# Output projection of the mixer split into three row groups with a reordered step schedule, and single-pass column sums in the convolution layer norm

A Trainium2 kernel in Tile, reviewed for correctness before it was run.

## The reference

~~~python
import jax, jax.numpy as jnp
from jax import lax
import numpy as np
D_MODEL = 1024
BATCH = 1
SEQ = 512
DEPTH = 2
DEC_BATCH = 8
DEC_SEQ = 1
PAST_LEN = 1024
PAGE_SIZE = 128
RET_HEADS = 4
RET_DK = 64
RET_DV = 128
RET_CHUNK = 128
ATT_HEADS = 4
KV_HEADS = 2
HEAD_DIM = 64
WINDOW = 128
ATT_BLOCK = 128
CONV_CH = 256
CONV_K = 31
FFN_DIM = 2816
EPS = 1e-6
NEG_INF = -1e30
SPLITS = (RET_HEADS * RET_DK, RET_HEADS * RET_DK, RET_HEADS * RET_DV, RET_HEADS * RET_DV,
          ATT_HEADS * HEAD_DIM, KV_HEADS * HEAD_DIM, KV_HEADS * HEAD_DIM, 2 * CONV_CH)
IN_DIM = sum(SPLITS)
MIX_DIM = RET_HEADS * RET_DV + ATT_HEADS * HEAD_DIM + CONV_CH
kernel_name = 'hymba_style_retention_swa_conformer_step'
def rms_norm(x, g):
    xf = x.astype(jnp.float32)
    y = xf * lax.rsqrt(jnp.mean(xf * xf, axis=-1, keepdims=True) + EPS)
    return (y * g.astype(jnp.float32)).astype(x.dtype)
def layer_norm(x, g, b):
    xf = x.astype(jnp.float32)
    mu = jnp.mean(xf, axis=-1, keepdims=True)
    var = jnp.mean(jnp.square(xf - mu), axis=-1, keepdims=True)
    y = (xf - mu) * lax.rsqrt(var + EPS) * g.astype(jnp.float32) + b.astype(jnp.float32)
    return y.astype(x.dtype)
def swiglu_ffn(x, wg, wu, wd):
    return (jax.nn.silu(x @ wg) * (x @ wu)) @ wd
def retention_log_decay():
    return jnp.log1p(-jnp.exp2(-5.0 - jnp.arange(RET_HEADS, dtype=jnp.float32)))
def alibi_slopes():
    return jnp.exp2(-8.0 * (jnp.arange(ATT_HEADS, dtype=jnp.float32) + 1.0) / ATT_HEADS)
def retention(q, k, v, s0):
    B, L = q.shape[:2]
    c = RET_CHUNK if L % RET_CHUNK == 0 else L
    n = L // c
    lg = retention_log_decay()
    pos = jnp.arange(c, dtype=jnp.float32)
    diff = pos[:, None] - pos[None, :]
    inner_decay = jnp.where(diff >= 0, jnp.exp(lg[:, None, None] * jnp.maximum(diff, 0.0)), 0.0)
    q_decay = jnp.exp(lg[:, None] * (pos + 1.0))
    k_decay = jnp.exp(lg[:, None] * (c - 1.0 - pos))
    chunk_decay = jnp.exp(lg * c)
    def to_chunks(t):
        return t.astype(jnp.float32).reshape(B, n, c, RET_HEADS, t.shape[-1]).transpose(1, 0, 3, 2, 4)
    qc = to_chunks(q)
    kc = to_chunks(k * (RET_DK ** -0.5))
    vc = to_chunks(v)
    def step(s, inp):
        qi, ki, vi = inp
        a = jnp.einsum('bhid,bhjd->bhij', qi, ki) * inner_decay
        o = (jnp.einsum('bhij,bhjv->bhiv', a, vi)
             + jnp.einsum('bhid,bhdv->bhiv', qi, s) * q_decay[:, :, None])
        s = s * chunk_decay[:, None, None] + jnp.einsum('bhjd,bhjv->bhdv', ki * k_decay[:, :, None], vi)
        return s, o
    s_final, o = lax.scan(step, s0.astype(jnp.float32), (qc, kc, vc))
    o = o.transpose(1, 0, 3, 2, 4).reshape(B, L, RET_HEADS, RET_DV)
    return o, s_final
def swa_attention(q, k, v, k_buf, v_buf, sinks, base_pos):
    B, L = q.shape[:2]
    P = k_buf.shape[1]
    G = ATT_HEADS // KV_HEADS
    k_all = jnp.concatenate([k_buf.astype(k.dtype), k], axis=1)
    v_all = jnp.concatenate([v_buf.astype(v.dtype), v], axis=1)
    bq = ATT_BLOCK if L % ATT_BLOCK == 0 else L
    nb = L // bq
    kidx = jnp.arange(nb)[:, None] * bq + jnp.arange(bq + P)[None, :]
    kb = jnp.take(k_all, kidx, axis=1)
    vb = jnp.take(v_all, kidx, axis=1)
    qb = q.reshape(B, nb, bq, KV_HEADS, G, HEAD_DIM)
    s = jnp.einsum('bnqhgd,bnshd->bnhgqs', qb, kb).astype(jnp.float32)
    qpos = base_pos + jnp.arange(L).reshape(nb, bq)
    kpos = base_pos - P + kidx
    dist = qpos[:, :, None] - kpos[:, None, :]
    valid = (dist >= 0) & (dist < WINDOW) & (kpos[:, None, :] >= 0)
    slopes = alibi_slopes().reshape(KV_HEADS, G)
    bias = -slopes[None, :, :, None, None] * dist[:, None, None].astype(jnp.float32)
    s = jnp.where(valid[:, None, None], s + bias, NEG_INF)
    sink = jnp.broadcast_to(sinks.astype(jnp.float32).reshape(KV_HEADS, G)[None, None, :, :, None, None],
                            s.shape[:-1] + (1,))
    p = jax.nn.softmax(jnp.concatenate([s, sink], axis=-1), axis=-1)[..., :-1]
    o = jnp.einsum('bnhgqs,bnshd->bnqhgd', p.astype(v.dtype), vb).reshape(B, L, ATT_HEADS * HEAD_DIM)
    return o, k_all[:, -WINDOW:], v_all[:, -WINDOW:]
def conformer_conv(a, gate, buf, w, b, ln_g, ln_b, pw):
    u = a * jax.nn.sigmoid(gate)
    u_all = jnp.concatenate([buf.astype(u.dtype), u], axis=1)
    y = lax.conv_general_dilated(u_all, w[:, None, :].astype(u.dtype), (1,), 'VALID',
                                 dimension_numbers=('NWC', 'WIO', 'NWC'),
                                 feature_group_count=CONV_CH) + b
    y = jax.nn.silu(layer_norm(y, ln_g, ln_b))
    return y @ pw, u_all[:, -(CONV_K - 1):]
def layer(x, ret_s, k_buf, v_buf, conv_buf, base_pos, p):
    B, L, _ = x.shape
    x = x + 0.5 * swiglu_ffn(rms_norm(x, p['ffn1_norm']), p['ffn1_wg'], p['ffn1_wu'], p['ffn1_wd'])
    h = rms_norm(x, p['mix_norm'])
    z = h @ p['w_in']
    rq, rk, rv, rg, aq, ak, av, cu = jnp.split(z, np.cumsum(SPLITS)[:-1].tolist(), axis=-1)
    o_r, ret_new = retention(rq.reshape(B, L, RET_HEADS, RET_DK), rk.reshape(B, L, RET_HEADS, RET_DK),
                             rv.reshape(B, L, RET_HEADS, RET_DV), ret_s)
    o_r = rms_norm(o_r, p['ret_norm_g']).astype(x.dtype).reshape(B, L, RET_HEADS * RET_DV) * jax.nn.silu(rg)
    q = rms_norm(aq.reshape(B, L, ATT_HEADS, HEAD_DIM), p['q_norm_g']) * (HEAD_DIM ** -0.5)
    k = rms_norm(ak.reshape(B, L, KV_HEADS, HEAD_DIM), p['k_norm_g'])
    v = av.reshape(B, L, KV_HEADS, HEAD_DIM)
    o_a, k_new, v_new = swa_attention(q, k, v, k_buf, v_buf, p['sinks'], base_pos)
    ca, cg = jnp.split(cu, 2, axis=-1)
    o_c, conv_new = conformer_conv(ca, cg, conv_buf, p['conv_w'], p['conv_b'], p['conv_ln_g'],
                                   p['conv_ln_b'], p['conv_pw'])
    y = jnp.concatenate([o_r, o_a.astype(x.dtype), o_c.astype(x.dtype)], axis=-1) @ p['w_out']
    x = x + y
    x = x + 0.5 * swiglu_ffn(rms_norm(x, p['ffn2_norm']), p['ffn2_wg'], p['ffn2_wu'], p['ffn2_wd'])
    return x, ret_new, k_new, v_new, conv_new
def setup_inputs(seed: int = 0) -> dict:
    key = jax.random.key(seed)
    ks = iter(jax.random.split(key, 32))
    f32 = jnp.float32
    def nrm(shape, scale):
        return jax.random.normal(next(ks), shape, f32) * scale
    def gain(shape):
        return 1.0 + nrm(shape, 0.1)
    swa_buf = min(WINDOW, PAST_LEN)
    return {
        'x_prompt': nrm((BATCH, SEQ, D_MODEL), 1.0),
        'x_sample': nrm((DEC_BATCH, DEC_SEQ, D_MODEL), 1.0),
        'state_ret': nrm((DEPTH, DEC_BATCH, RET_HEADS, RET_DK, RET_DV), 0.5),
        'cache_k_win': nrm((DEPTH, DEC_BATCH, swa_buf, KV_HEADS, HEAD_DIM), 1.0),
        'cache_v_win': nrm((DEPTH, DEC_BATCH, swa_buf, KV_HEADS, HEAD_DIM), 1.0),
        'state_conv': nrm((DEPTH, DEC_BATCH, CONV_K - 1, CONV_CH), 0.5),
        'ffn1_norm': gain((DEPTH, D_MODEL)),
        'ffn1_wg': nrm((DEPTH, D_MODEL, FFN_DIM), D_MODEL ** -0.5),
        'ffn1_wu': nrm((DEPTH, D_MODEL, FFN_DIM), D_MODEL ** -0.5),
        'ffn1_wd': nrm((DEPTH, FFN_DIM, D_MODEL), FFN_DIM ** -0.5),
        'mix_norm': gain((DEPTH, D_MODEL)),
        'w_in': nrm((DEPTH, D_MODEL, IN_DIM), D_MODEL ** -0.5),
        'ret_norm_g': gain((DEPTH, RET_HEADS, RET_DV)),
        'q_norm_g': gain((DEPTH, HEAD_DIM)),
        'k_norm_g': gain((DEPTH, HEAD_DIM)),
        'sinks': nrm((DEPTH, ATT_HEADS), 0.5),
        'conv_w': nrm((DEPTH, CONV_K, CONV_CH), CONV_K ** -0.5),
        'conv_b': nrm((DEPTH, CONV_CH), 0.02),
        'conv_ln_g': gain((DEPTH, CONV_CH)),
        'conv_ln_b': nrm((DEPTH, CONV_CH), 0.02),
        'conv_pw': nrm((DEPTH, CONV_CH, CONV_CH), CONV_CH ** -0.5),
        'w_out': nrm((DEPTH, MIX_DIM, D_MODEL), MIX_DIM ** -0.5),
        'ffn2_norm': gain((DEPTH, D_MODEL)),
        'ffn2_wg': nrm((DEPTH, D_MODEL, FFN_DIM), D_MODEL ** -0.5),
        'ffn2_wu': nrm((DEPTH, D_MODEL, FFN_DIM), D_MODEL ** -0.5),
        'ffn2_wd': nrm((DEPTH, FFN_DIM, D_MODEL), FFN_DIM ** -0.5),
    }
def reference(x_prompt, x_sample, state_ret, cache_k_win, cache_v_win, state_conv,
              ffn1_norm, ffn1_wg, ffn1_wu, ffn1_wd, mix_norm, w_in, ret_norm_g, q_norm_g, k_norm_g,
              sinks, conv_w, conv_b, conv_ln_g, conv_ln_b, conv_pw, w_out,
              ffn2_norm, ffn2_wg, ffn2_wu, ffn2_wd):
    B = x_prompt.shape[0]
    dt = x_prompt.dtype
    hp, hs = x_prompt, x_sample
    ret_p, ret_s, kp, ks_, vp, vs, cp, cs = [], [], [], [], [], [], [], []
    for l in range(DEPTH):
        p = dict(ffn1_norm=ffn1_norm[l], ffn1_wg=ffn1_wg[l], ffn1_wu=ffn1_wu[l], ffn1_wd=ffn1_wd[l],
                 mix_norm=mix_norm[l], w_in=w_in[l], ret_norm_g=ret_norm_g[l], q_norm_g=q_norm_g[l],
                 k_norm_g=k_norm_g[l], sinks=sinks[l], conv_w=conv_w[l], conv_b=conv_b[l],
                 conv_ln_g=conv_ln_g[l], conv_ln_b=conv_ln_b[l], conv_pw=conv_pw[l], w_out=w_out[l],
                 ffn2_norm=ffn2_norm[l], ffn2_wg=ffn2_wg[l], ffn2_wu=ffn2_wu[l], ffn2_wd=ffn2_wd[l])
        hp, r1, k1, v1, c1 = layer(
            hp,
            jnp.zeros((B, RET_HEADS, RET_DK, RET_DV), jnp.float32),
            jnp.zeros((B, WINDOW, KV_HEADS, HEAD_DIM), dt),
            jnp.zeros((B, WINDOW, KV_HEADS, HEAD_DIM), dt),
            jnp.zeros((B, CONV_K - 1, CONV_CH), dt),
            0, p)
        hs, r2, k2, v2, c2 = layer(hs, state_ret[l], cache_k_win[l], cache_v_win[l], state_conv[l],
                                   PAST_LEN, p)
        ret_p.append(r1); ret_s.append(r2)
        kp.append(k1); ks_.append(k2)
        vp.append(v1); vs.append(v2)
        cp.append(c1); cs.append(c2)
    return (hp, hs, jnp.stack(ret_p), jnp.stack(ret_s), jnp.stack(kp), jnp.stack(ks_),
            jnp.stack(vp), jnp.stack(vs), jnp.stack(cp), jnp.stack(cs))
_drawn_inputs = setup_inputs
def setup_inputs(seed=0):
    import zlib
    import numpy as np
    out = dict(_drawn_inputs(seed))
    spreads = {}
    factors = {'q_norm_g': 3.873, 'sinks': 8.0, 'conv_b': 3.648, 'conv_ln_b': 7.222}
    for name, (base, spread) in spreads.items():
        noise = np.random.default_rng([zlib.crc32(name.encode()), seed]).standard_normal(out[name].shape)
        drawn = base * np.exp(spread * noise) if base else spread * noise
        out[name] = __import__('jax').numpy.asarray(drawn.astype(out[name].dtype))
    for name, factor in factors.items():
        out[name] = (out[name] * factor).astype(out[name].dtype)
    return out
~~~

## The kernel before

This version passed the check below.

Parts that the change does not touch are left out, as marked.

~~~python
import math
from contextlib import ExitStack
import numpy as np
import concourse.bass as bass
import concourse.tile as tile
from concourse import mybir
from concourse._compat import with_exitstack
F32 = mybir.dt.float32
F32R = mybir.dt.float32r
AF = mybir.ActivationFunctionType
ALU = mybir.AluOpType
AX = mybir.AxisListType
DEPTH, D, SEQ, NB = 2, 1024, 512, 8
KD = D // 128
NT = SEQ + NB
HN = NT // 2
FFN = 2816
NF = FFN // 128
PAIRED = (5, 6, 7, 9, 10, 11, 13, 14, 15, 17, 18, 20, 21)
GROUPS = ((0, 8, True), (8, 16, True), (16, 22, False))
JP = 4
CK = 31
EPS = 1e-6
UNIT = 2 * NT
CT = 8
PC = JP * 128
PRODUCTS = ("a11", "s1", "s2", "a12", "s3", "s4", "a22")
LNEXP, SILU = "natural_log_exp_and_others", "silu_and_others"
P_OFF, P_COLS = {}, 0
for _n, _w in (
    ("ffn1_norm", KD), ("mix_norm", KD), ("ffn2_norm", KD), ("ret_g", 4), ("q_g", 1), ("k_g", 1),
    ("sinks", 4), ("sink32", 1), ("conv_w", 2 * CK), ("conv_b", 2), ("ln_g", 2), ("ln_b", 2),
):
    P_OFF[_n] = P_COLS
    P_COLS += _w
C_OFF, C_COLS = {}, 0
for _n, _w in (
    ("ident", 128), ("kdec", 4), ("cd", 2), ("gs", 2), ("bias", 1024), ("decT", 512), ("qdec", 256), ("bias32", 128),
    ("blk64", 128),
):
    C_OFF[_n] = C_COLS
    C_COLS += _w
C_MIX = C_OFF["bias"]
def shape_constants():
    c = np.zeros((128, C_COLS), np.float64)
    def put(name, a):
        a = np.asarray(a, np.float64)
        a = a.reshape(a.shape[0], -1)
        c[: a.shape[0], C_OFF[name] : C_OFF[name] + a.shape[1]] = a
    h = np.arange(4)
    lg = np.log1p(-np.exp2(-5.0 - h))
    slope = np.exp2(-2.0 * (h + 1.0))
    p = np.arange(128)
    put("ident", np.eye(128))
    j, i = p[:, None, None], p[None, None, :]
    put("decT", np.where(i >= j, 0.125 * np.exp(-lg[None, [0, 2, 1, 3], None] * (j + 1)), 0.0))
    head = 2 * np.arange(2)[None, :] + (p // 64)[:, None]
    put("qdec", np.exp(lg[head][:, :, None] * (i + 1)))
    put("kdec", 0.125 * np.exp(lg[None, :] * (127 - p[:, None])))
    put("cd", np.exp(lg[head] * 128))
    put("gs", np.exp(lg[head]))
    dist = p[:, None, None] + 128 - np.arange(256)[None, None, :]
    put("bias", np.where((dist >= 0) & (dist < 128), -slope[None, :, None] * dist, -1e30))
    r = np.arange(32)
    put("bias32", -slope[r // 8][:, None] * ((128 - p) % 128)[None, :])
    put("blk64", ((p // 64)[:, None] == (p // 64)[None, :]) / 64.0)
    return c.astype(np.float32)
ORDER = """
CG0 al nrm h nrm pw l nrm pw h nrm l nrm CG0 rd RK0 CG0 CA0 h RK0 l CA1 CA0 h CG0 t l t t t CG1 t h t l t t t t CA1 t
RV1 h CG1 t CG1 l t t t t RV2 h t t RV1 l t t t t RV3 t RV1 h t RV2 l t t t t t RK1 h l t RV3 RV2 t ts ts RV1 RK1 t h
l RV2 RV1 RK1 RK1 RV2 RQ0 RK1 CG1 t t t t RQ0 t t h t l t t t t RQ1 RV3 RV0 h RQ1 qr l t t t t t RG0 t h t RV0 l t t t
RG0 t t RV0 AQ0 h t RG0 l t t t t AQ1 h AQ0 l t t RV0 h RV3 AQ1 RV3 RV0 t ri2 t AQ1 rv ri0 rv AQ1 RK0 cv ri0 AQ0 AQ0
rl AK0 AQ1 cv ri2 AQ1 rs0 cv RK0 rs0 AQ1 l h rs1 AV0 l rs1 AK0 AK0 RG1 h AK0 AV0 l AV0 rm RG1 h RG1 l AQ0 rm rm cv AQ0
RG2 AQ0 cv qs cv RG3 h RG2 cv l RG2 cv h RG3 AV0 RG3 cv AV0 RK0 kv cv kv cv kv AK0 l AK0 ri2 AK0 AK0 ri0 ri2 s1 ri0 n0
n2 s1 n1 n0 n3 s0 n3 n2 s0 n0 n1 n0 s3 s1 g0 n2 s1 n1 n2 g0 s1 n1 g2 n3 g1 s1 g1 g0 n3 g3 s0 s1 sa s2 g2 s3 g1 g3 s3
s1 s1 g2 g3 s0 s0 s1 sa a0 s3 s3 s2 a1 sa a0 s2 sa a2 a1 h s2 s2 l s3 a2 a3 s3 sa s3 a3 h sa s0 l s3 sa s0 s3 s0 sa s0
s2 a4 s0 s2 a5 a4 a6 a5 sa h s2 a6 a7 s2 s2 b0 l h l b1 b0 b0 b1 b0 b0 b2 h b0 b1 b1 b2 b1 b2 b1 b2 b3 l b4 h b3 b3 l
b2 b3 b5 b4 b3 b2 b4 b3 b4 b6 h b5 b5 l b4 b5 b7 a7 b6 b5 b4 b5 b6 b6 b7 b6 b7 b6 b7 b7 b7
""".split()
START = "x0 h0 x1 s0 s1 h1 x2 x3 s2 h2 x4 s3 x5 s4 h3 x6 s5 x7 s6 s7 c2".split()
OUT = dict(a=("R0", "R1", "R2", "R3"), b=("A0", "A1", "C0", "C1"))
def ffn_steps():
    steps = [("hidden", f) for f in range(NF)]
    for n, g in reversed(list(enumerate(GROUPS))):
        steps.insert(min(g[1] + 1, NF), ("down", n))
    return steps
def ffn_tiles(first, gate, up):
    return [(o, k) for k in range(KD) for o in (gate, up)] if first else [(o, k) for o in (gate, up) for k in range(KD)]
def streams():
    w_in = [n for i, n in enumerate(ORDER) if len(n) == 3 and n[:2].isupper() and n not in ORDER[:i]]
    w_out = [(r, int(n[1])) for i, n in enumerate(ORDER) if n[0] in OUT and n[1:].isdigit() and n not in ORDER[:i] for r in OUT[n[0]]]
    return w_in, w_out
MIX_CHUNKS = (len(streams()[0]) * KD + len(streams()[1])) // CT
RAW = 4
@with_exitstack
def step_kernel(ctx: ExitStack, tc: tile.TileContext, io: dict):
    nc = tc.nc
    def pool(name, bufs, **kw):
        return ctx.enter_context(tc.tile_pool(name=name, bufs=bufs, **kw))
    const = pool("const", 1)
    wraw = pool("wraw", RAW)
    wspl = pool("wspl", 3)
    units = pool("units", 22)
    work = pool("work", 6)
    small = pool("small", 1)
    psum = pool("psum", 4, space=bass.MemoryType.PSUM)
    dram = pool("dram", 2, space=bass.MemoryType.DRAM)
    x = const.tile([128, KD, NT], F32, name="x")
    xh = const.tile([128, KD, NT], F32R, name="xh")
    xl = const.tile([128, KD, NT], F32R, name="xl")
    acc = const.tile([128, NT], F32, name="acc")
    R = const.tile([128, NT], F32, name="R")
    Rd = const.tile([128, 2, NT], F32, name="Rd")
    par = const.tile([128, DEPTH, P_COLS], F32, name="par")
    cc = const.tile([128, C_MIX], F32, name="cc")
    mixc = []
    epst = const.tile([128, 1], F32, name="epst")
    ones = {}
    def cst(name, *shape):
        n = int(np.prod(shape))
        c = C_OFF[name]
        if c < C_MIX:
            a = cc[:, c : c + n]
        else:
            c -= C_MIX
            a = mixc[c // 1024][:, c % 1024 : c % 1024 + n]
        if len(shape) == 2:
            a = a.rearrange("p (a b) -> p a b", a=shape[0])
        return a
    def prm(l, name, i=0, n=1):
        o = P_OFF[name] + i
        return par[:, l, o : o + n]
    ident = cst("ident", 128)
    def v2(t):
        return t.rearrange("p (a b) -> p a b", a=2)
    def unit(dt=F32):
        return units.tile([128, UNIT], dt, tag="m", name="m")
    def load_mix_constants():
        mixc[:] = [unit() for _ in range(2)]
        for t, a in zip(mixc, io["cm"]):
            nc.gpsimd.dma_start(t[:, :1024], a)
    def wt(name, n=NT, dt=F32, bufs=None):
        return work.tile([128, n], dt, tag="t", name=name)
    def ptile():
        return psum.tile([128, 2, 512], F32, tag="o", name="o")
    NCH = io["w"].shape[0]
    seq, slot = [], [0]
    def add_chunks(n):
        for _ in range(n):
            seq.append(("chunk", chunk[0]))
            slot.append(slot[-1] + 2)
# ... lines 152 to 176 left out
    def load(dma=True):
        while loaded[0] < NCH and (loaded[0] < RAW or loaded[0] - RAW in done):
            i = loaded[0]
            loaded[0] += 1
            raw[i] = wraw.tile([128, CT * 128], F32, tag="w", name="w")
            if dma:
                nc.sync.dma_start(raw[i], io["w"][i])
    def sums(u):
# ... lines 185 to 191 left out
        (a21, a11), (a22, a12) = ((raw[j][:, :PC], raw[j][:, PC:]) for j in (i, i + 1))
        if name == "s1":
            nc.vector.tensor_add(Rd[:, 0, :PC], a21, a22)
        elif name == "s2":
            nc.vector.tensor_sub(a21, a21, a11)
            nc.vector.tensor_add(Rd[:, 1, :PC], a21, a22)
        elif name == "s4":
            nc.vector.tensor_sub(Rd[:, 0, :PC], a12, Rd[:, 1, :PC])
    def source(u):
# ... lines 201 to 203 left out
        if name[0] == "a":
            return dict(a11=raw[i][:, PC:], a12=raw[i + 1][:, PC:], a22=raw[i + 1][:, :PC])[name]
        return raw[i][:, :PC] if name == "s3" else Rd[:, int(name == "s2"), :PC]
    def parts_of(u):
        tag = ("wh", "wl")
        if seq[u][0] == "chunk":
            return tuple(wspl.tile([128, CT * 128], F32R, tag=t, name=t) for t in tag)
        t = tag[slot[u] % 2]
        w = wspl.tile([128, CT * 128], F32R, tag=t, name=t)
# ... lines 213 to 222 left out
    def split_lo(n=9):
        for u in pending[:n]:
            h, lo = spl[u]
            nc.vector.tensor_sub(lo, source(u), h.bitcast(F32))
            name, i = seq[u]
            if name in ("chunk", "s3", "a22"):
                done.add(i + (name == "a22"))
                load()
# ... lines 231 to 274 left out
    def split(h, lo, src):
        nc.scalar.copy(h, src)
        nc.vector.tensor_sub(lo, src, h.bitcast(F32))
    def colsum(o, w, parts):
        for i, v in enumerate(parts):
            for s in range(2):
# ... lines 281 to 287 left out
    def rsqrt(out, o):
        m = o[:, :, :HN]
        y0, t = wt("y0"), wt("nt")
        table(LNEXP)
        nc.scalar.activation(v2(y0), m, AF.Ln, bias=epst)
# ... lines 293 to 297 left out
    def prep(l, gain, k):
# ... lines 299 to 304 left out
        yield
        s = acc if k == 0 else wt("sq")
        nc.scalar.activation(s, x[:, k], AF.Square)
        yield
# ... lines 309 to 311 left out
    def norm():
        ah, al = wt("ah", dt=F32R), wt("al", dt=F32R)
        nc.scalar.copy(ah, acc)
        yield
        nc.vector.tensor_sub(al, acc, ah.bitcast(F32))
        yield
        o = ptile()
        colsum(o, ones[1024], (ah, al))
        yield
        yield from rsqrt(R, o)
# ... lines 322 to 339 left out
    def hidden(norm, first):
# ... lines 341 to 345 left out
        if first:
            run(norm)
        t, u = wt("t"), wt("u")
        nc.vector.tensor_mul(v2(t), og[:, :, :HN], v2(R))
        nc.vector.tensor_mul(v2(u), ou[:, :, :HN], v2(R))
# ... lines 351 to 358 left out
    MEET = dict(a11=(0, 0), a12=(0, 1), s4=(0, 2), s2=(1, 0), s1=(1, 1), a22=(1, 2), s3=(1, 3))
    def meet(b, t):
        return {n: (b, t)[i][c] for n, (i, c) in MEET.items()}
    def halves(h, lo):
        return [tuple(z[:, i * HN : (i + 1) * HN] for z in (h, lo)) for i in range(4)]
# ... lines 364 to 373 left out
    def input_sums(l, name, j, xs):
# ... lines 375 to 377 left out
        xs.append(meet(b, halves(th, tl)))
        xg = wt("xg"), wt("xg")
        for t, k in zip(xg, (e, o)):
            nc.scalar.activation(t, x[:, k], AF.Copy, scale=prm(l, name, k))
# ... lines 382 to 404 left out
    def seven(blocks, late, last, early=None):
# ... lines 406 to 409 left out
        advance()
        product("s1", m5, blocks, True)
        if early:
            early(m5)
        advance()
        product("s2", c22, blocks, False)
        nc.scalar.copy(c12, c22)
        advance()
        product("a12", c11, blocks, False)
        advance()
        product("s3", c22, blocks, False)
        nc.scalar.copy(c21, c22)
        advance()
# ... lines 423 to 437 left out
    def pair_hidden(blocks):
        t, u, v = wt("t"), wt("u"), wt("v")[:, :HN]
        def late(c12, c22, m5):
            for d, c in ((t, c12), (u, c22)):
# ... lines 442 to 482 left out
    def mix(l, after):
        ret, att, conv = {}, {}, {}
        rk = small.tile([128, 20], F32, tag="rt", name="rt")
        rt, kdr = rk[:, :4], rk[:, 4:].rearrange("p (c h) -> p c h", c=4)
        su = small.tile([128, 80], F32, tag="su", name="su")
        vs, ks = su[:, :32].rearrange("p (h b) -> p h b", h=4), su[:, 32:48].rearrange("p (a b) -> p a b", a=2)
        qs = su[:, 48:80].rearrange("p (a b e) -> p a b e", a=2, e=2)
        nc.gpsimd.memset(qs, 0.0)
        pw = (const.tile([128, 512], F32R, tag="pwh", name="pwh"), const.tile([128, 512], F32R, tag="pwl", name="pwl"))
        pwr = wt("pwr")[:, :512]
        nc.sync.dma_start(pwr, io["pw"][l])
        def two(t):
# ... lines 495 to 507 left out
        def pw_split():
            if l == 0:
                nc.vector.tensor_copy(ones[64], cst("blk64", 128))
            nc.scalar.copy(pw[0], pwr)
            yield
# ... lines 513 to 516 left out
                nc.vector.tensor_mul(
                    Rd[:, a, :SEQ].rearrange("p (c t) -> p c t", c=4), R[:, :SEQ].rearrange("p (c t) -> p c t", c=4),
                    cst("qdec", 2, 128)[:, a].unsqueeze(1).to_broadcast([128, 4, 128]),
                )
                nc.vector.tensor_copy(Rd[:, a, SEQ:], R[:, SEQ:])
            yield
        def token_scales():
            o = ptile()
            for c in range(4):
                nc.tensor.transpose(
                    o[:, 0, 32 * c : 32 * c + 32], R[:32, c * 128 : (c + 1) * 128], ident[:32, :32]
                )
            yield
            nc.vector.tensor_copy(rt, o[:, 0, :128].rearrange("p (c r) -> p c r", c=4)[:, :, 0])
            nc.vector.tensor_mul(
                kdr, rt.unsqueeze(2).to_broadcast([128, 4, 4]), cst("kdec", 4).unsqueeze(1).to_broadcast([128, 4, 4])
            )
            yield
        def conv_a(c):
            o = in_tile()
            yield
            if c == 0:
                conv["y"] = two(unit())
            u = unit()
            ub = u[:, : 30 + SEQ]
            flat = u[:, 30 + SEQ : 30 + SEQ + NB * CK]
            us = flat.rearrange("p (b t) -> p b t", b=NB)
            nc.gpsimd.memset(ub[:, :30], 0.0)
            nc.sync.dma_start(flat, io["s_conv"][l, c])
            a = wt("ca")
            nc.vector.scalar_tensor_tensor(v2(a), o[:, :, :HN], 0.5, v2(R), op0=ALU.mult, op1=ALU.mult)
            conv[c] = a, ub, us, flat
            yield
        def conv_g(c):
            o = in_tile()
            yield
            g = wt("cg")
            nc.vector.tensor_mul(v2(g), o[:, :, :HN], v2(R))
            yield
            table(SILU)
            nc.scalar.activation(g, g, AF.Tanh, scale=0.5)
            yield
            a, ub, us, flat = conv[c]
            nc.vector.scalar_tensor_tensor(ub[:, 30:], g[:, :SEQ], 1.0, a[:, :SEQ], op0=ALU.add, op1=ALU.mult)
            nc.vector.scalar_tensor_tensor(us[:, :, 30], g[:, SEQ:], 1.0, a[:, SEQ:], op0=ALU.add, op1=ALU.mult)
            nc.gpsimd.dma_start(io["o_convp"][l, c], ub[:, SEQ:])
            nc.gpsimd.dma_start(io["o_convs"][l, c], flat)
            yield
        def conv_taps():
            for c in range(2):
                y = conv["y"][:, c]
                ub, us = conv[c][1:3]
                bias = prm(l, "conv_b", c)
                for j in range(CK):
                    w = prm(l, "conv_w", c * CK + j)
                    if j == 0:
                        nc.vector.tensor_scalar(y[:, :SEQ], ub[:, :SEQ], w, bias, op0=ALU.mult, op1=ALU.add)
                    else:
                        nc.vector.scalar_tensor_tensor(
                            y[:, :SEQ], ub[:, j : j + SEQ], w, y[:, :SEQ], op0=ALU.mult, op1=ALU.add
                        )
                    yield
                t = wt("cs")[:, : NB * CK].rearrange("p (b t) -> p b t", b=NB)
                w = prm(l, "conv_w", c * CK, CK).unsqueeze(1).to_broadcast([128, NB, CK])
                nc.vector.tensor_mul(t, us, w)
                nc.vector.reduce_sum(y[:, SEQ:], t, axis=AX.X)
                nc.vector.tensor_scalar(y[:, SEQ:], y[:, SEQ:], bias, None, op0=ALU.add)
                yield
        def conv_rest():
            y = conv["y"]
            o = ptile()
            colsum(o, ones[256], [y[:, 0], y[:, 1]])
            yield
            yc = two(unit())
            for c in range(2):
                nc.vector.tensor_sub(v2(yc[:, c]), v2(y[:, c]), o[:, :, :HN])
            yield
            nc.scalar.activation(y, yc, AF.Square)
            yield
            o = ptile()
            colsum(o, ones[256], [y[:, 0], y[:, 1]])
            yield
            r = wt("lnr")
            yield from rsqrt(r, o)
            for c in range(2):
                nc.vector.tensor_mul(y[:, c], yc[:, c], r)
            yield
            hi, lo = two(unit(F32R)), two(unit(F32R))
            table(SILU)
            for c in range(2):
                nc.scalar.activation(
                    y[:, c], y[:, c], AF.Silu, scale=prm(l, "ln_g", c), bias=prm(l, "ln_b", c)
                )
                nc.scalar.copy(hi[:, c], y[:, c])
            yield
            for c in range(2):
                nc.vector.tensor_sub(lo[:, c], y[:, c], hi[:, c].bitcast(F32))
            yield
            os = []
            for m in range(2):
                o = ptile()
                os.append(o)
                for k in range(2):
                    s = slice(k * 256 + m * 128, k * 256 + m * 128 + 128)
                    mm3(o, (pw[0][:, s], pw[1][:, s]), hi[:, k], lo[:, k], k == 0, k == 1)
            yield
            hl = two(unit(F32R)), two(unit(F32R))
            for m, o in enumerate(os):
                nc.scalar.copy(v2(hl[0][:, m]), o[:, :, :HN])
            yield
            for m, o in enumerate(os):
                nc.vector.tensor_sub(v2(hl[1][:, m]), o[:, :, :HN], v2(hl[0][:, m]).bitcast(F32))
            conv["o"] = hl
            yield
        def att_load():
            for n in "kv":
                att[n + "flat"] = t = unit()[:, :1024]
                att[n + "new"] = t.rearrange("p (b j) -> p b j", b=NB)
                nc.sync.dma_start(t, io["c_" + n][l])
            m = att["m"] = unit()
            att["vtk"] = m[:, :512].rearrange("p (c d) -> p c d", c=4)
            nc.gpsimd.memset(m[:, 512:768], 0.0)
            yield
        def att_qk(g):
            o = in_tile()
            yield
            a = wt("az")
            nc.vector.tensor_mul(v2(a), o[:, :, :HN], v2(R))
            yield
            s, hl = wt("asq"), two(unit(F32R))
            nc.scalar.activation(s, a, AF.Square)
            nc.scalar.copy(hl[:, 0], s)
            yield
            nc.vector.tensor_sub(hl[:, 1], s, hl[:, 0].bitcast(F32))
            yield
            o = ptile()
            colsum(o, ones[64], (hl[:, 0], hl[:, 1]))
            yield
            r = wt("ar")
            yield from rsqrt(r, o)
            if g is not None:
                q = get(att, "q", lambda: two(unit()))[:, g]
                nc.vector.scalar_tensor_tensor(q, a, qg8[:, l : l + 1], r, op0=ALU.mult, op1=ALU.mult)
                yield
                return
            kT = att["k"] = unit()[:, :NT]
            nc.vector.scalar_tensor_tensor(kT, a, prm(l, "k_g"), r, op0=ALU.mult, op1=ALU.mult)
            yield
            nc.scalar.copy(att["knew"][:, :, 0], kT[:, SEQ:])
            nc.gpsimd.dma_start(io["o_kp"][l], kT[:, SEQ - 128 : SEQ])
            nc.gpsimd.dma_start(io["o_ks"][l], att["kflat"])
            yield
        def att_v():
# ... lines 670 to 685 left out
            vs = small.tile([NB, 128], F32, tag="vs", name="vs")
# ... lines 687 to 696 left out
        def att_prompt(n):
            nh = 1 if n == 0 else 2
            nk, c0 = 128 * nh, max(n - 1, 0)
            st = small.tile([128, 16], F32, tag=f"st{n % 2}", name="st")
            ng, den, es = (st[:, 4 * i : 4 * i + 4] for i in range(3))
            o = ptile()
            sc = o.rearrange("p a (b s) -> p (a b) s", b=2)
            for h in range(4):
                v, g = h // 2, h % 2
                s = slice(64 * v, 64 * v + 64)
                nc.tensor.matmul(
                    sc[:, h, :nk], lhsT=att["q"][s, g, n * 128 : (n + 1) * 128],
                    rhs=att["k"][s, c0 * 128 : c0 * 128 + nk], start=True, stop=True,
                )
            yield
            P = unit()[:, : 4 * nk].rearrange("p (h s) -> p h s", h=4)
# ... lines 713 to 737 left out
            PT = unit()
# ... lines 739 to 741 left out
            for g in range(2):
                for v in range(2):
                    for s in range(nh):
                        i = (2 * v + g) * nh + s
                        nc.tensor.matmul(
                            o[64 * v : 64 * v + 64, 0, g * 128 : (g + 1) * 128],
                            lhsT=att["vtk"][:, c0 + s, 64 * v : 64 * v + 64], rhs=PT[:, i * 128 : (i + 1) * 128],
                            start=s == 0, stop=s == nh - 1,
                        )
# ... lines 751 to 764 left out
        def att_sample():
            st = small.tile([32, 4], F32, tag="st32", name="st32")
            ng, den, es = (st[:, i : i + 1] for i in range(3))
            p32 = small.tile([32, 128], F32, tag="p32", name="p32")
# ... lines 769 to 826 left out
        def ret_v(h):
            o = in_tile()
            yield
            vT = wt("vT")
            nc.scalar.copy(v2(vT), o[:, :, :HN])
            yield
# ... lines 833 to 845 left out
        def ret_vs():
# ... lines 847 to 849 left out
            vst = small.tile([32, 128], F32, tag="p32", name="vst")
            nc.scalar.copy(vst, o[:32, 0, :128])
            sc = ret["sc"] = dram.tile([32, 128], F32, tag="sc", name="sc")
            nc.gpsimd.dma_start(sc, vst)
            yield
        def ret_load():
            ret["sflat"] = [unit()[:, :1024] for _ in range(2)]
            ret["s0"] = [t.rearrange("p (b v) -> p b v", b=NB) for t in ret["sflat"]]
            ret["vb"] = [unit()[:, :1024].rearrange("p (b v) -> p b v", b=NB) for _ in range(2)]
            for a in range(2):
# ... lines 860 to 866 left out
        def ret_state(a):
            s0, vb = ret["s0"][a], ret["vb"][a]
            kb = ks[:, a].unsqueeze(2).to_broadcast([128, NB, 128])
            nc.vector.scalar_tensor_tensor(vb, vb, 0.125, kb, op0=ALU.mult, op1=ALU.mult)
            yield
            nc.vector.scalar_tensor_tensor(s0, s0, cst("gs", 2)[:, a : a + 1], vb, op0=ALU.mult, op1=ALU.add)
            nc.gpsimd.dma_start(io["o_rets"][l, a], ret["sflat"][a])
            yield
        def ret_kv():
            kv = [ptile() for _ in range(2)]
            for c in range(4):
                for h in range(4):
                    a, e = divmod(h, 2)
                    nc.tensor.matmul(
                        kv[c // 2][64 * e : 64 * e + 64, c % 2, a * 128 : (a + 1) * 128],
                        lhsT=ret["ktk"][:, c, 64 * h : 64 * h + 64], rhs=ret["vtk"][c // 2][:, c % 2, h],
                        start=True, stop=True,
                    )
            yield
            S = ret["S"] = unit()[:, :1024].rearrange("p (c a v) -> p c a v", c=4, a=2)
            nc.scalar.copy(S[:, 0], kv[0][:, 0, :256].rearrange("p (a v) -> p a v", a=2))
            yield
            for c in range(1, 4):
                for a in range(2):
                    nc.vector.scalar_tensor_tensor(
                        S[:, c, a], S[:, c - 1, a], cst("cd", 2)[:, a : a + 1],
                        kv[c // 2][:, c % 2, a * 128 : (a + 1) * 128], op0=ALU.mult, op1=ALU.add,
                    )
            for e in range(2):
# ... lines 896 to 905 left out
        def ret_sample_q():
            for e in range(2):
                s = slice(64 * e, 64 * e + 64)
                nc.scalar.copy(qs[s, :, :, e], ret["q"][s, :, SEQ:])
            yield
        def ret_prompt(c0):
            o = ptile()
            sc = o.rearrange("p e (i a t) -> p e i a t", i=2, a=2)
            for i in range(2):
                t = slice((c0 + i) * 128, (c0 + i + 1) * 128)
                for h in range(4):
                    a, e = divmod(h, 2)
# ... lines 918 to 923 left out
            for i in range(2):
                nc.vector.scalar_tensor_tensor(
                    au[:, i], sc[:, :, i], rt[:, c0 + i : c0 + i + 1],
                    cst("decT", 512).rearrange("p (e a t) -> p e a t", e=2, a=2), op0=ALU.mult, op1=ALU.mult,
                )
# ... lines 929 to 931 left out
            for i in range(2):
                c = c0 + i
                for a in range(2):
                    for e in range(2):
# ... lines 936 to 939 left out
            for i in range(2):
                c = c0 + i
                t = slice(c * 128, (c + 1) * 128)
                for a in range(2):
# ... lines 944 to 951 left out
            for a in range(2):
                t = ret_o(a)[:, :, c0 * 128 : (c0 + 2) * 128]
                nc.scalar.copy(t.rearrange("p e (i t) -> p e i t", i=2), oo[:, :, :, a])
            yield
        def ret_o(a):
            return get(ret, ("oT", a), lambda: two(unit()))
        def ret_sample():
            o = ptile()
            for a in range(2):
                for b in range(NB):
                    i = a * 16 + 2 * b
                    nc.tensor.matmul(
                        o[:, 0, i : i + 2], lhsT=ret["s0"][a][:, b], rhs=qs[:, a, b], start=True, stop=True
                    )
                yield
            for a in range(2):
                nc.scalar.copy(
                    ret_o(a)[:, :, SEQ:], o[:, 0, 16 * a : 16 * a + 16].rearrange("p (b e) -> p e b", e=2)
                )
            yield
        def ret_norm(h):
            oT = ret_o(h // 2)[:, h % 2]
            s = wt("rsq")
            nc.scalar.activation(s, oT, AF.Square)
            yield
            o = ptile()
            colsum(o, ones[128], [s])
            yield
            r = wt("rr")
            yield from rsqrt(r, o)
            nc.vector.scalar_tensor_tensor(oT, oT, prm(l, "ret_g", h), r, op0=ALU.mult, op1=ALU.mult)
            yield
        def ret_gate(h):
            o = in_tile()
            yield
            sg = get(ret, ("g", h // 2), lambda: two(unit()))[:, h % 2]
            nc.vector.tensor_mul(v2(sg), o[:, :, :HN], v2(R))
            yield
            table(SILU)
            nc.scalar.activation(sg, sg, AF.Silu)
            yield
        def ret_out(h):
            sg, oT = ret["g", h // 2][:, h % 2], ret_o(h // 2)[:, h % 2]
            nc.vector.tensor_mul(sg, sg, oT)
            yield
            hi, lo = ret["hl", h] = xh[:, h], xl[:, h]
            nc.scalar.copy(hi, sg)
            yield
            nc.vector.tensor_sub(lo, sg, hi.bitcast(F32))
            yield
        def row_input(name):
            j = int(name[1])
            if name[0] == "R":
                return ret["hl", j]
            h_, l_ = (att if name[0] == "A" else conv)["o"]
            return h_[:, j], l_[:, j]
        def out(names, m, last):
            o = ptile()
            for i, n in enumerate(names):
                mm3(o, next_tile(False), *row_input(n), i == 0, i == len(names) - 1)
            yield
            nc.vector.tensor_add(v2(x[:, m]), v2(x[:, m]), o[:, :, :HN])
            yield
            if last:
                yield from after(m)
        def chunk_hi():
            while True:
                split_hi()
                yield
        def chunk_lo():
            while True:
                split_lo(1)
                yield
        steps = dict(
            h=chunk_hi(), l=chunk_lo(), nrm=norm(), pw=pw_split(), rd=decayed(), ts=token_scales(), t=conv_taps(),
            cv=conv_rest(), al=att_load(), AK0=att_qk(None), AV0=att_v(), qs=att_sample_q(), qr=ret_sample_q(), sa=att_sample(),
            rv=ret_vs(), rl=ret_load(), kv=ret_kv(), rm=ret_sample(), ri0=ret_prompt(0), ri2=ret_prompt(2),
        )
        for i in range(KD):
            steps.update({n + str(i): out(rows, i, n == max(OUT)) for n, rows in OUT.items()})
        for i in range(4):
            steps.update({
                f"RV{i}": ret_v(i), f"RG{i}": ret_gate(i), f"n{i}": ret_norm(i), f"g{i}": ret_out(i),
                f"s{i}": att_prompt(i),
            })
        for i in range(2):
            steps.update({
                f"CA{i}": conv_a(i), f"CG{i}": conv_g(i), f"AQ{i}": att_qk(i), f"RK{i}": ret_k(i),
                f"RQ{i}": ret_q(i), f"rs{i}": ret_state(i),
            })
        for name in ORDER:
            next(steps[name])
    ctx.enter_context(tc.manual_schedule())
    nc.vector.memset(epst, EPS)
    nc.scalar.dma_start(par, io["par"])
    load(False)
    spl[0], spl[1] = parts_of(0), parts_of(1)
    nxt[0] = 2
    done.update((0, 1))
    def load_x(a, b):
        nc.sync.dma_start(x[:, a:b], io["x"][a:b].rearrange("k p t -> p k t"))
    def half(f, i):
        s = slice(i % 2 * 512, i % 2 * 512 + 512)
        f(i // 2, s)
    def half_load(i, s):
        nc.sync.dma_start(raw[i][:, s], io["w"][i][:, s])
    def half_split(i, s):
        split(spl[i][0][:, s], spl[i][1][:, s], raw[i][:, s])
    load_x(0, 1)
    half(half_load, 0)
    load_x(1, 2)
    half(half_load, 1)
    load_x(2, 4)
    half(half_load, 2)
    load_x(4, 6)
    half(half_load, 3)
    load_x(6, 8)
    nc.sync.dma_start(raw[2], io["w"][2])
    nc.sync.dma_start(cc, io["cc"])
    nc.sync.dma_start(raw[3], io["w"][3])
    onef = wt("onef")[:, :128]
    nc.vector.memset(onef, 1.0 / 1024)
    ones[1024] = const.tile([128, 128], F32R, tag="one1024", name="one1024")
    nc.vector.tensor_copy(ones[1024], onef)
    ones[64] = const.tile([128, 128], F32R, tag="one64", name="one64")
    for n in (256, 128):
        ones[n] = const.tile([128, 128], F32, tag=f"one{n}", name=f"one{n}")
        nc.vector.memset(ones[n], 1.0 / n)
    nsink = const.tile([128, DEPTH, 5], F32, name="nsink")
    nc.vector.tensor_scalar(nsink, par[:, :, P_OFF["sinks"] : P_OFF["sinks"] + 5], -1.0, None, op0=ALU.mult)
    qg8 = const.tile([128, DEPTH], F32, name="qg8")
    for l in range(DEPTH):
        nc.vector.tensor_scalar(qg8[:, l : l + 1], prm(l, "q_g"), 0.125, None, op0=ALU.mult)
    table(LNEXP)
    parts = [prep(0, "ffn1_norm", k) for k in range(KD)]
    for step in START:
        if step[0] == "h":
            half(half_split, int(step[1]))
        elif step[0] == "c":
            split_hi()
            split_lo()
        elif step[0] == "x":
            next(parts[int(step[1])])
            next(parts[int(step[1])])
        else:
            run(parts[int(step[1])])
    first_norm = norm()
    next(first_norm)
    next(first_norm)
    def store(m):
# ... lines 1102 to 1110 left out
def host_arrays(i):
    f = {n: np.asarray(a) for n, a in i.items()}
    c = np.ascontiguousarray
    a = {}
# ... lines 1115 to 1143 left out
    w = f["w_in"]
    rq, rk, rv, rg, aq, ak, av, ca, cg = np.split(w, [256, 512, 1024, 1536, 1792, 1920, 2048, 2304], axis=2)
    aq = aq.reshape(DEPTH, D, 2, 2, 64).transpose(0, 1, 3, 2, 4).reshape(DEPTH, D, 256)
    by = dict(RQ=rq, RK=rk, RV=rv, RG=rg, AQ=aq, AK=ak, AV=av, CA=ca, CG=cg)
    w = np.concatenate([by[n[:2]][:, :, int(n[2]) * 128 : int(n[2]) * 128 + 128] for n in w_in], axis=2)
    w_in = cols(w).reshape(DEPTH, -1, 128, 1024)
    w = f["w_out"]
    att = w[:, 512:768].reshape(DEPTH, 2, 2, 64, D).transpose(0, 2, 1, 3, 4).reshape(DEPTH, 256, D)
    row = {f"R{h}": w[:, h * 128 : h * 128 + 128] for h in range(4)}
    row.update({f"A{g}": att[:, g * 128 : g * 128 + 128] for g in range(2)})
    row.update({f"C{g}": w[:, 768 + g * 128 : 896 + g * 128] for g in range(2)})
    w_out = np.stack([row[r].reshape(DEPTH, 128, KD, 128)[:, :, m] for r, m in w_out], axis=1)
    w_out = w_out.reshape(DEPTH, -1, CT, 128, 128).transpose(0, 1, 3, 2, 4).reshape(DEPTH, -1, 128, 1024)
    a["w"] = np.concatenate([ffn[0], w_in, w_out, ffn[1]], axis=1).reshape(-1, 128, 1024)
    a["pw"] = c(f["conv_pw"].reshape(DEPTH, 2, 128, 256).transpose(0, 2, 1, 3)).reshape(DEPTH, 128, 512)
    def feat(v):
        return v.reshape(DEPTH, -1, 128).transpose(2, 0, 1)
    def rows(v, n):
        return np.broadcast_to(v[None], (128, DEPTH, n))
    sink32 = np.tile(np.repeat(f["sinks"], 8, axis=1), (1, 4)).T[:, :, None]
    par = dict(
        ffn1_norm=feat(f["ffn1_norm"]), mix_norm=feat(f["mix_norm"]), ffn2_norm=feat(f["ffn2_norm"]),
        ret_g=f["ret_norm_g"].transpose(2, 0, 1),
        q_g=np.tile(f["q_norm_g"], (1, 2)).T[:, :, None], k_g=np.tile(f["k_norm_g"], (1, 2)).T[:, :, None],
        sinks=rows(f["sinks"], 4), sink32=sink32,
        conv_w=f["conv_w"].reshape(DEPTH, CK, 2, 128).transpose(3, 0, 2, 1).reshape(128, DEPTH, 2 * CK),
        conv_b=feat(f["conv_b"]), ln_g=feat(f["conv_ln_g"]), ln_b=feat(f["conv_ln_b"]),
# ... lines 1171 to 1178 left out
    a["c_v"] = f["cache_v_win"].reshape(DEPTH, NB, 128, 128).transpose(0, 2, 1, 3).reshape(DEPTH, 128, 1024)
    return {n: c(v) for n, v in a.items()}
OUTS = dict(
    y=(KD, 128, NT), o_retp=(DEPTH, 4, 64, 128), o_rets=(DEPTH, 2, 128, 1024), o_kp=(DEPTH, 128, 128),
# ... lines 1183 to 1185 left out
def kernel(**inputs):
# ... lines 1187 to 1191 left out
    for n, a in arrays.items():
        io[n] = nc.dram_tensor(f"in_{n}", a.shape, mybir.dt.from_np(a.dtype), kind="ExternalInput").ap()
    for n, s in OUTS.items():
        io[n] = nc.dram_tensor(f"out_{n}", s, F32, kind="ExternalOutput").ap()
    with tile.TileContext(nc) as tc:
        step_kernel(tc, io)
    r = _run(nc, [{f"in_{n}": a for n, a in arrays.items()}], core_ids=[0])
    o = {n: np.asarray(r.results[0][f"out_{n}"]) for n in OUTS}
    y = o["y"].reshape(D, NT).T
# ... lines 1201 to 1217 left out
~~~

## The change

The convolution rows of the output projection become their own pass `c`, issued as soon as `conv["o"]` exists, so TensorE has work while retention norms and attention softmax occupy the other engines. The attention pass `b` shrinks to two row blocks and still triggers the following `prep`. Weight splits `h` and `l` move in `ORDER` to follow the new chunk consumption. The layer norm adds its two channel blocks on VectorE first, which halves the fp32 matmuls in each column sum.

~~~diff
--- before.py
+++ after.py
@@ -66,20 +66,21 @@
     put("blk64", ((p // 64)[:, None] == (p // 64)[None, :]) / 64.0)
     return c.astype(np.float32)
 ORDER = """
 CG0 al nrm h nrm pw l nrm pw h nrm l nrm CG0 rd RK0 CG0 CA0 h RK0 l CA1 CA0 h CG0 t l t t t CG1 t h t l t t t t CA1 t
-RV1 h CG1 t CG1 l t t t t RV2 h t t RV1 l t t t t RV3 t RV1 h t RV2 l t t t t t RK1 h l t RV3 RV2 t ts ts RV1 RK1 t h
-l RV2 RV1 RK1 RK1 RV2 RQ0 RK1 CG1 t t t t RQ0 t t h t l t t t t RQ1 RV3 RV0 h RQ1 qr l t t t t t RG0 t h t RV0 l t t t
-RG0 t t RV0 AQ0 h t RG0 l t t t t AQ1 h AQ0 l t t RV0 h RV3 AQ1 RV3 RV0 t ri2 t AQ1 rv ri0 rv AQ1 RK0 cv ri0 AQ0 AQ0
-rl AK0 AQ1 cv ri2 AQ1 rs0 cv RK0 rs0 AQ1 l h rs1 AV0 l rs1 AK0 AK0 RG1 h AK0 AV0 l AV0 rm RG1 h RG1 l AQ0 rm rm cv AQ0
-RG2 AQ0 cv qs cv RG3 h RG2 cv l RG2 cv h RG3 AV0 RG3 cv AV0 RK0 kv cv kv cv kv AK0 l AK0 ri2 AK0 AK0 ri0 ri2 s1 ri0 n0
-n2 s1 n1 n0 n3 s0 n3 n2 s0 n0 n1 n0 s3 s1 g0 n2 s1 n1 n2 g0 s1 n1 g2 n3 g1 s1 g1 g0 n3 g3 s0 s1 sa s2 g2 s3 g1 g3 s3
-s1 s1 g2 g3 s0 s0 s1 sa a0 s3 s3 s2 a1 sa a0 s2 sa a2 a1 h s2 s2 l s3 a2 a3 s3 sa s3 a3 h sa s0 l s3 sa s0 s3 s0 sa s0
-s2 a4 s0 s2 a5 a4 a6 a5 sa h s2 a6 a7 s2 s2 b0 l h l b1 b0 b0 b1 b0 b0 b2 h b0 b1 b1 b2 b1 b2 b1 b2 b3 l b4 h b3 b3 l
-b2 b3 b5 b4 b3 b2 b4 b3 b4 b6 h b5 b5 l b4 b5 b7 a7 b6 b5 b4 b5 b6 b6 b7 b6 b7 b6 b7 b7 b7
+RV1 h CG1 t CG1 l t t t t RV2 h t t RV1 l t t t t RV3 t RV1 h t RV2 l t t t t t RK1 h l t RV3 RV2 t ts ts RV1 RK1 t h l
+RV2 RV1 RK1 RK1 RV2 RQ0 RK1 CG1 t t t t RQ0 t t h t l t t t t RQ1 RV3 RV0 h RQ1 qr l t t t t t RG0 t h t RV0 l t t t
+RG0 t t RV0 AQ0 h t RG0 l t t t t AQ1 h AQ0 l t t RV0 h RV3 AQ1 RV3 RV0 t ri2 t AQ1 rv ri0 rv AQ1 RK0 cv ri0 AQ0 AQ0 rl
+AK0 AQ1 cv ri2 AQ1 rs0 cv RK0 rs0 AQ1 l h rs1 AV0 l rs1 AK0 AK0 RG1 h AK0 AV0 l AV0 rm RG1 h RG1 l AQ0 rm rm cv AQ0 RG2
+AQ0 cv qs cv RG3 h RG2 cv l RG2 cv h RG3 AV0 RG3 cv AV0 RK0 kv cv kv cv kv AK0 l AK0 ri2 AK0 AK0 ri0 ri2 s1 c0 c0 ri0
+n0 n2 s1 n1 n0 n3 s0 n3 n2 s0 n0 n1 n0 s3 s1 g0 n2 s1 n1 n2 g0 c1 c1 s1 n1 c2 c2 g2 c3 c3 n3 h c4 c4 g1 l s1 g1 g0 n3
+g3 s0 s1 sa c5 c5 c6 c6 c7 c7 h s2 l g2 s3 g1 g3 s3 s1 s1 g2 g3 s0 s0 s1 sa a0 s3 s3 s2 a1 h sa a0 s2 l sa a2 a1 s2 s2
+s3 a2 a3 h s3 sa s3 l a3 sa s0 s3 sa s0 s3 s0 sa s0 s2 a4 s0 s2 a5 h a4 a6 a5 l sa s2 a6 a7 h s2 s2 b0 l b1 b0 b0 b1 b0
+b0 b2 b0 b1 b1 b2 b1 b2 b1 b2 b3 h b4 b3 b3 l b2 b3 b5 b4 b3 b2 b4 b3 b4 b6 b5 b5 b4 b5 b7 a7 b6 b5 b4 b5 b6 b6 b7 b6
+b7 b6 b7 b7 b7
 """.split()
 START = "x0 h0 x1 s0 s1 h1 x2 x3 s2 h2 x4 s3 x5 s4 h3 x6 s5 x7 s6 s7 c2".split()
-OUT = dict(a=("R0", "R1", "R2", "R3"), b=("A0", "A1", "C0", "C1"))
+OUT = dict(a=("R0", "R1", "R2", "R3"), b=("A0", "A1"), c=("C0", "C1"))
 def ffn_steps():
     steps = [("hidden", f) for f in range(NF)]
     for n, g in reversed(list(enumerate(GROUPS))):
         steps.insert(min(g[1] + 1, NF), ("down", n))
@@ -583,19 +584,23 @@
                 nc.vector.tensor_scalar(y[:, SEQ:], y[:, SEQ:], bias, None, op0=ALU.add)
                 yield
         def conv_rest():
             y = conv["y"]
-            o = ptile()
-            colsum(o, ones[256], [y[:, 0], y[:, 1]])
+            ys = wt("ys")
+            nc.vector.tensor_add(ys, y[:, 0], y[:, 1])
+            o = ptile()
+            colsum(o, ones[256], [ys])
             yield
             yc = two(unit())
             for c in range(2):
                 nc.vector.tensor_sub(v2(yc[:, c]), v2(y[:, c]), o[:, :, :HN])
             yield
             nc.scalar.activation(y, yc, AF.Square)
-            yield
-            o = ptile()
-            colsum(o, ones[256], [y[:, 0], y[:, 1]])
+            ys = wt("ys")
+            nc.vector.tensor_add(ys, y[:, 0], y[:, 1])
+            yield
+            o = ptile()
+            colsum(o, ones[256], [ys])
             yield
             r = wt("lnr")
             yield from rsqrt(r, o)
             for c in range(2):
@@ -1027,9 +1032,9 @@
             cv=conv_rest(), al=att_load(), AK0=att_qk(None), AV0=att_v(), qs=att_sample_q(), qr=ret_sample_q(), sa=att_sample(),
             rv=ret_vs(), rl=ret_load(), kv=ret_kv(), rm=ret_sample(), ri0=ret_prompt(0), ri2=ret_prompt(2),
         )
         for i in range(KD):
-            steps.update({n + str(i): out(rows, i, n == max(OUT)) for n, rows in OUT.items()})
+            steps.update({n + str(i): out(rows, i, n == "b") for n, rows in OUT.items()})
         for i in range(4):
             steps.update({
                 f"RV{i}": ret_v(i), f"RG{i}": ret_gate(i), f"n{i}": ret_norm(i), f"g{i}": ret_out(i),
                 f"s{i}": att_prompt(i),
~~~

## The check

The check is the build for the chip, then a run in the instruction-level simulator with its race detector on. The run must end, and the outputs must be finite and agree with the reference within bounds. The ways it can end:

A. it passes
B. a data race: two accesses to the same memory (SBUF, PSUM or DRAM) that nothing orders, a PSUM bank conflict among them
C. a semaphore race: a wait that different increments can meet, or an increment or clear that is not ordered with a wait and can change what the wait sees
D. deadlock or hang: instructions wait on each other for ever, whether the build finds the cycle, the simulator stops, or the run times out
E. NaN or inf turns up in an output or on the way
F. wrong values: finite, but they differ from the reference by more than the check allows
G. a read of memory that was never written or still holds another tile's data, or an access out of bounds
H. the build refuses the kernel: no space, an operand or instruction that the hardware rules do not allow, or a check of the builder such as low-precision accumulation
I. the chip stops the program with an error

## The review, before the run

**Step counts.** Every token is a `next()`, so one token too many raises StopIteration, except for `h` and `l`, whose generators are `while True`.
- Each `c0`..`c7` appears twice, matching the two yields of `out` when `last` is false.
- `a*` stays at 2, `b*` at 6, `s*` at 10, `sa` at 9, `n*` at 4 and `g*` at 3.
- `conv_rest` keeps its number of yields. All 11 `cv` tokens come before the first `c0`, so `conv["o"]` is set.
- With `c`, `h` and `l` removed, the old and new orders are identical.

**Weight order.** `streams()` builds the host layout from first appearances in `ORDER`, and `next_tile(False)` consumes at those same places.
- `cv` is excluded by `n[1:].isdigit()`.
- The last input block, `RG3`, first appears before `c0`, so `w_in` still precedes `w_out`.
- There are 16+32+16 = 64 tiles, so `MIX_CHUNKS` stays 28. The order holds 28 `h` and 28 `l`, as before.

**wspl, 3 slots per tag.** The old order consumes chunk 24 at `b0` with only 23 `l` done, so two chunks are already split on entry. At `c0`, chunks 20, 21 and 22 are split and hold all three slots.
- `c0`–`c3` use chunk 20, and the next `h` follows `c3`.
- `c4`–`c7` use chunk 21, and `h` follows `c7`.
- `a1`, `a3`, `a5` and `a7` finish chunks 22–25, and an `h` comes after each.
- `b3` finishes chunk 26 and the last `h` follows it.

Every new split therefore finds a slot whose matmuls are already issued. Each chunk's `l` precedes its first use; for example `b0` needs 25 and has 26. The mixer leaves the same two-unit lead for the next FFN.

**PSUM, 4 slots of two banks.** Each `c` tile lives across two adjacent tokens, so at most three others may be live.
- At `c0`: `ri0`'s output and `s1`'s scores, 2.
- At `c1`: `s3(1)` filled the pool with n3, n2, n1 and s3, then the last `n2` freed one. That leaves 3, so `c1` fits exactly.
- At `c2`–`c4`: `n1` has finished, so at most 3 even if `s1` holds a tile.
- At `c5`–`c7`: the next PSUM allocation in the old order is `s2`'s first `ptile()`, so at most 3 were live there.

**Work pool, 6 slots: the least trusted place.** The first `ys` is written and read within one step. The second is written after `Square` at the third `cv` and read at the fourth, a long stretch later.
- Inside that stretch the seventh `AQ1` step holds AQ0's `az`, AQ1's `az`, `y0`, `nt` and `ar`, plus `ys`: exactly 6.
- AQ0's `asq` ended at its fourth step. `vT` of `ret_v`, `ca`, `cg` and `pwr` are finished. AV0 has not started, and AK0 has only its PSUM tile.
- After that step the count falls to 2 and rises to about 4 before the fourth `cv`.
- The part of `ret_k` that is hidden could break this only by holding a work tile. Its keys must persist for the later retention steps, so a unit is far likelier.

**Ordering and hazards.** Tile orders the conflicting accesses of the changed steps. `c` adds into `x[:, m]` on VectorE after the mixer norm has consumed `x`. The late second `a7` step still precedes `b7`'s add and `prep`. `n == "b"` correctly replaces `max(OUT)`, which would now select `c`. `xh[:, :4]` is rewritten by `prep` only after `a7`'s matmuls. `conv["o"]` is released earlier, so unit pressure falls.

**Numerics.** `ys` is an fp32 sum fed to the same `ones[256]`, and `colsum` with one part is already used by `ret_norm`. Squares are written before the second sum. Accumulation order into `x` changes only rounding. Shapes are `[128, NT]` on both sides.

Chances: A 87%, B 1%, C 1%, D 5%, E 1%, F 2%, G 1%, H 2%, I 0%.
Forecast: A

## The result

The version passed the check. It also gave the right result on a Trainium2 chip.

## An earlier try

An earlier version of this change deadlocked:

~~~text
DeadlockException: Deadlock detected!
Tile w_6269 (needed by I-6270, InstDMACopy from kernel.py::184) is waiting for a slot of tag 'w' (without tag= or offset=, a tile's tag is its name) of pool 'wraw' (bufs=4); all of that tag's slots are held by w_5819, w_5838, w_5995, w_6087.
Tile wh_6250 (needed by I-6252, InstTensorCopy from kernel.py::222) is waiting for a slot of tag 'wh' (without tag= or offset=, a tile's tag is its name) of pool 'wspl' (bufs=3); all of that tag's slots are held by wh_5832, wh_5982, wh_6000.
Tile o_6210 (needed by I-6211, InstMatmult from kernel.py::267) is waiting for a slot of tag 'o' (without tag= or offset=, a tile's tag is its name) of pool 'psum' (bufs=4); all of that tag's slots are held by o_6180, o_6183, o_6198, o_6205.
If the tiles on a line above must be live at the same time, raise bufs= for their tag or give some of them another tag.
  line 1201, in kernel: with tile.TileContext(nc) as tc:
~~~

From that version to this one:

~~~diff
--- before.py
+++ after.py
@@ -65,24 +65,24 @@
     put("bias32", -slope[r // 8][:, None] * ((128 - p) % 128)[None, :])
     put("blk64", ((p // 64)[:, None] == (p // 64)[None, :]) / 64.0)
     return c.astype(np.float32)
 ORDER = """
 CG0 al nrm h nrm pw l nrm pw h nrm l nrm CG0 rd RK0 CG0 CA0 h RK0 l CA1 CA0 h CG0 t l t t t CG1 t h t l t t t t CA1 t
 RV1 h CG1 t CG1 l t t t t RV2 h t t RV1 l t t t t RV3 t RV1 h t RV2 l t t t t t RK1 h l t RV3 RV2 t ts ts RV1 RK1 t h l
 RV2 RV1 RK1 RK1 RV2 RQ0 RK1 CG1 t t t t RQ0 t t h t l t t t t RQ1 RV3 RV0 h RQ1 qr l t t t t t RG0 t h t RV0 l t t t
 RG0 t t RV0 AQ0 h t RG0 l t t t t AQ1 h AQ0 l t t RV0 h RV3 AQ1 RV3 RV0 t ri2 t AQ1 rv ri0 rv AQ1 RK0 cv ri0 AQ0 AQ0 rl
 AK0 AQ1 cv ri2 AQ1 rs0 cv RK0 rs0 AQ1 l h rs1 AV0 l rs1 AK0 AK0 RG1 h AK0 AV0 l AV0 rm RG1 h RG1 l AQ0 rm rm cv AQ0 RG2
-AQ0 cv qs cv RG3 h RG2 cv l RG2 cv h RG3 AV0 RG3 cv AV0 RK0 kv cv kv cv kv AK0 l AK0 ri2 AK0 AK0 ri0 ri2 s1 c0 ri0 n0
-n2 s1 n1 n0 c0 n3 s0 n3 n2 s0 n0 n1 n0 s3 c1 c2 c1 c3 h c2 c4 c3 l c4 s1 g0 n2 s1 n1 n2 g0 s1 n1 g2 n3 g1 s1 g1 g0 n3
-g3 s0 s1 sa c5 c6 c5 c7 h c6 c7 s2 l g2 s3 g1 g3 s3 s1 s1 g2 g3 s0 s0 s1 sa a0 s3 s3 s2 a1 h sa a0 s2 l sa a2 a1 s2 s2
+AQ0 cv qs cv RG3 h RG2 cv l RG2 cv h RG3 AV0 RG3 cv AV0 RK0 kv cv kv cv kv AK0 l AK0 ri2 AK0 AK0 ri0 ri2 s1 c0 c0 ri0
+n0 n2 s1 n1 n0 n3 s0 n3 n2 s0 n0 n1 n0 s3 s1 g0 n2 s1 n1 n2 g0 c1 c1 s1 n1 c2 c2 g2 c3 c3 n3 h c4 c4 g1 l s1 g1 g0 n3
+g3 s0 s1 sa c5 c5 c6 c6 c7 c7 h s2 l g2 s3 g1 g3 s3 s1 s1 g2 g3 s0 s0 s1 sa a0 s3 s3 s2 a1 h sa a0 s2 l sa a2 a1 s2 s2
 s3 a2 a3 h s3 sa s3 l a3 sa s0 s3 sa s0 s3 s0 sa s0 s2 a4 s0 s2 a5 h a4 a6 a5 l sa s2 a6 a7 h s2 s2 b0 l b1 b0 b0 b1 b0
-b0 b2 b0 b1 b1 b2 b1 b2 b1 b2 b3 h b4 b3 b3 l b2 b3 b5 b4 b3 b2 b4 b3 b4 b6 b5 b5 b4 b5 b7 h a7 b6 b5 l b4 b5 b6 b6 b7
-b6 b7 b6 b7 b7 b7
+b0 b2 b0 b1 b1 b2 b1 b2 b1 b2 b3 h b4 b3 b3 l b2 b3 b5 b4 b3 b2 b4 b3 b4 b6 b5 b5 b4 b5 b7 a7 b6 b5 b4 b5 b6 b6 b7 b6
+b7 b6 b7 b7 b7
 """.split()
 START = "x0 h0 x1 s0 s1 h1 x2 x3 s2 h2 x4 s3 x5 s4 h3 x6 s5 x7 s6 s7 c2".split()
 OUT = dict(a=("R0", "R1", "R2", "R3"), b=("A0", "A1"), c=("C0", "C1"))
 def ffn_steps():
     steps = [("hidden", f) for f in range(NF)]
     for n, g in reversed(list(enumerate(GROUPS))):
         steps.insert(min(g[1] + 1, NF), ("down", n))
     return steps
 def ffn_tiles(first, gate, up):
~~~

## Which parts matter

Each of these was run through the same check:

- the change without its part at lines 70 to 81 (from `RV1 h CG1 t CG1 l t t t t RV2 h t t RV1 l t t t t RV3 t RV1 h t RV2 l `) of the kernel before: passed the check
- the change without its part at lines 587 to 588 (from `o = ptile()`) of the kernel before: passed the check
- the change without its part at lines 595 to 597 (from `yield`) of the kernel before: passed the check

## Why

**PSUM slots are the tight resource, and the earlier try shows where.** All four slots of tag `o` were held when o_6210 waited. The printed numbers can be counted against `ORDER`, taking tiles and instructions to share one counter, as w_6269 and I-6270 suggest.

- `n3 n2` each open a tile and issue two matmuls of `colsum`. This gives o_6180 and o_6183, three apart.
- `n1` opens o_6198.
- `s3` opens o_6205 and issues four score matmuls, 6206 to 6209.
- The next token of that try is `c1`, so o_6210 and I-6211 are its tile and its first matmul.

Two `mm3` calls at six matmuls each make twelve per `c` step. Counting on through `c1 c2 c1 c3 h` lands on wh_6250 for that `h`. Through `c2 c4 c3 l` it lands on w_6269.

**The cycle, in code order.** The holders `n3`, `n2`, `n1` and `s3` open first, then `c1` asks for a fifth slot. The remaining tokens of all four holders come later, after `c4`. The `h` in between needs a `wh` slot, and all three are held. By the review's count they hold chunks 20 to 22, and chunk 20 is released only by matmuls through `c3`, behind the blocked `c1`. The chunk load at w_6269 waits behind that. The VectorE add of `c1`, in `nc.vector.tensor_add(v2(x[:, m]), ...)`, also precedes the holders' later VectorE work.

**Why this order holds.** `c1 c1` now follows `n2 s1 n1 n2 g0`. By the review's count the last `n2` has given back its tile, so `n3`, `n1`, `s3` and `c1` make four. Each `c` pair is adjacent, so its tile opens and is given back before another `c` opens. `c5 c5 c6 c6 c7 c7` stands just before `h s2`, and the first step of `s2` needed a slot at that place in the old order too. The earlier try had `c1` just after `s3`, interleaved with `c2` to `c4`, and deadlocked; moving `c1` alone was not run.

**Split weights.** `c0` to `c3` use up chunk 20, and the next `h` follows in `c3 c3 n3 h`. The new order has 28 `h` and 28 `l`, matching `MIX_CHUNKS`. The earlier try had one more of each. Whether that extra pair would fail alone was not run.

**Weight layout.** `streams()` takes the tile order from `ORDER` and `OUT`, so the host array and `next_tile` move together.

**The last pass.** `n == "b"` keeps `prep` after the final add into `x`. `max(OUT)` would now be `"c"`. `b0` would then have two yields for six tokens, and its third `next` would raise StopIteration (not run).

**Column sums.** `ys` is the fp32 sum of the same two blocks against the same `ones[256]`. Leaving out either sum passed, so each of the two works in its old form beside the other's new form. Leaving out the new order and the new `OUT` also passed, so the layer-norm change does not depend on the `c` split.

**Not settled.** The end of `rsqrt`, the body of `split_hi` and most of `att_prompt` are left out. The exact instruction that frees each PSUM tile, and the engine that runs I-6252, are therefore not shown. The order fix and the removal of the extra `h`/`l` pair were made together. The review's work-pool count of exactly six is not confirmed; the pass shows that the pool did not deadlock.

## On a chip

This version also gave the right result on a Trainium2 chip, so that run bears out the simulator's pass. Whether the earlier `c` pass and the column sums over one part instead of two make the kernel faster is not shown by anything printed here.

## The review in hindsight

The forecast was right. The deciding step was the slot count at `c1`: "`s3(1)` filled the pool with n3, n2, n1 and s3, then the last `n2` freed one. That leaves 3, so `c1` fits exactly." The deadlock report of the earlier try supports the first half of that count, since its four holders fit n3, n2, n1 and s3; that the last `n2` frees one is consistent with the pass but not printed. The claim that chunks 20, 21 and 22 hold all three `wspl` slots at `c0` also agrees with the three `wh` holders.

One weak point is the ranking. The review called the work pool "the least trusted place" because `ys` makes exactly six. The PSUM count at `c1` had equally zero slack, sits where the order changed most, and is where the earlier try failed.

The bound for `c5`–`c7` is borrowed from the old order's pass, "so at most 3 were live there". A pass shows that the slot came in time. It does not strictly show that it was free at that point in code order, because another engine could still have released it.

## What to carry to other kernels

When steps are moved in a hand-written schedule, list the live PSUM tiles at every inserted step and find the token that gives each one back. A fifth tile asked for before any of four holders reaches its last read can deadlock, as the earlier try did here. Check the weight-buffer releases too, because a blocked matmul also keeps the slots that the next split and the next load need. Closing a step's tile before the next one opens keeps the count low where the pool is nearly full.
